# A change to a kernel

A Trainium2 kernel in raw Bass. Each change is traced through the code before it is run; then its result is given, and at the end why.

## The inputs

From the reference program:

~~~python
D_MODEL = 2048
BATCH = 1
SEQ = 256
DEPTH = 2
N_MIXERS = 2
N_RET_LAYERS = (DEPTH + 1) // 2
N_POOL_LAYERS = DEPTH // 2
EPS = 1e-6
N_RET_HEADS = 8
RET_QK_DIM = D_MODEL
RET_V_DIM = 2 * D_MODEL
RET_HEAD_QK = RET_QK_DIM // N_RET_HEADS
RET_HEAD_V = RET_V_DIM // N_RET_HEADS
RET_GATE_DIM = RET_V_DIM
RET_IN_COLS = 2 * RET_QK_DIM + RET_V_DIM + RET_GATE_DIM
RET_CHUNK = 128
ROPE_BASE = 10000.0
POOL_WIDTH = 2 * D_MODEL
POOL_WINDOWS = (2, 4, 8, 16)
POOL_GROUPS = len(POOL_WINDOWS)
POOL_GROUP_DIM = POOL_WIDTH // POOL_GROUPS
DEPTH_2 = 1
Q_BLOCK = 128
ROPE_THETA = 10000.0
NORM_EPS = 1e-6
MLA_HEADS = 8
MLA_NOPE_DIM = 128
MLA_ROPE_DIM = 64
MLA_V_DIM = 128
MLA_Q_LORA = 512
MLA_KV_LORA = 256
MLA_OUT = MLA_HEADS * MLA_V_DIM
DIFF_HEADS = 4
DIFF_HEAD_DIM = 128
DIFF_V_DIM = 2 * DIFF_HEAD_DIM
DIFF_W = DIFF_HEADS * 2 * DIFF_HEAD_DIM
DIFF_OUT = DIFF_HEADS * DIFF_V_DIM
MIX_WIDTH = MLA_OUT + DIFF_OUT
IN_WIDTH = sum(IN_SPLITS)
MEM_TOKENS = 256
X_HEADS = 4
def setup_inputs(seed=0):
    out = dict(first_inputs(seed))
    for name, value in second_inputs(seed + 1).items():
        if name != "x":
            out[name + "_2"] = value
    return out
def setup_inputs(seed=0):
    import zlib
    import numpy as np
    out = dict(_drawn_inputs(seed))
    spreads = {}
    factors = {'pool_b_grp': 5.028,
     'g_mix_2': 3.021,
     'g_q_lat_2': 8.0,
     'g_kv_lat_2': 8.0,
     'lambda_k1_2': 8.0,
     'g_diff_sub_2': 4.928,
     'g_xattn_2': 8.0,
     'g_mem_2': 8.0,
     'g_ffn_2': 4.295,
     'g_final_2': 2.738}
    for name, (base, spread) in spreads.items():
        noise = np.random.default_rng([zlib.crc32(name.encode()), seed]).standard_normal(out[name].shape)
        drawn = base * np.exp(spread * noise) if base else spread * noise
        out[name] = __import__('jax').numpy.asarray(drawn.astype(out[name].dtype))
    for name, factor in factors.items():
        out[name] = (out[name] * factor).astype(out[name].dtype)
    return out
~~~

## The kernel

This version passes the check below. Parts that the changes do not touch are left out, as marked.

~~~python
import math
from contextlib import ExitStack
import concourse.bass as bass
from concourse import mybir
import numpy as np
F32 = mybir.dt.float32
F32R = mybir.dt.float32r
I32 = mybir.dt.int32
ACT = mybir.ActivationFunctionType
ALU = mybir.AluOpType
AXX = mybir.AxisListType.X
P = 128
SEQ = 256
TT = SEQ // P
D = 2048
KT = D // P
NB = 512
UK = 4
RAW = 4
# ... lines 20 to 22 left out
RET_HEADS, RET_DK, RET_DV = 8, 256, 512
# ... lines 24 to 28 left out
MLA_HEADS, MLA_NOPE, MLA_ROPE, MLA_V = 8, 128, 64, 128
Q_LORA, KV_LORA = 512, 256
# ... lines 31 to 33 left out
COL_CKV, COL_DQ = Q_LORA, Q_LORA + KV_LORA + MLA_ROPE
CKV_N = KV_LORA + MLA_ROPE
# ... lines 36 to 43 left out
class Pos:
    def __init__(self, at, i=None, step=0):
        self.at, self.i, self.step = at, i, step
    def __add__(self, n):
        return Pos(self.at + n, self.i, self.step)
    def __sub__(self, n):
        return Pos(self.at - n, self.i, self.step)
    def __mod__(self, m):
        assert self.step % m == 0
        return self.at % m
    def __floordiv__(self, m):
        assert self.step % m == 0
        return Pos(self.at // m, self.i, self.step // m)
    def value(self, times=1, plus=0):
        v = self.at * times + plus
        return v if self.i is None else self.i * (self.step * times) + v
class Steps:
# ... lines 61 to 67 left out
    def enter(self, i, first, step):
        self.top, self.step = self.pos.at, step
        self.pos = Pos(self.top - first * step, i, step)
        self.start = self.pos.at
    def leave(self, turns):
        assert self.pos.at - self.start == self.step, (self.pos.at - self.start, self.step)
        self.pos = Pos(self.top + turns * self.step)
def build(nc, x, ret_norm, ret_w_in, ret_gn, ret_w_out, pool_norm, pool_w_in, pool_w_grp, pool_b_grp,
          pool_scale, pool_w_out, final_norm, mem, positions, g_mix, w_in, g_q_lat, w_uq, g_kv_lat,
          w_ukv, lambda_q1, lambda_k1, lambda_q2, lambda_k2, g_diff_sub, w_out, g_xattn, g_mem, w_xq,
          w_xk, w_xv, w_xo, g_ffn, w_gate, w_up, w_down, g_final,
          identity, ret_cos, ret_sin, decay, band, inv_freq, out):
    with ExitStack() as ctx:
        def sb(name, shape, dt=F32):
            return ctx.enter_context(nc.sbuf_tensor(name, shape, dt))
        def sem(name):
            return ctx.enter_context(nc.semaphore(name))
        def stage(*tensors):
            with ExitStack() as st:
                made = [st.enter_context(nc.sbuf_tensor(t[0], t[1], t[2] if len(t) > 2 else F32)) for t in tensors]
            return made
        raw = sb("raw", [P, RAW, 2, 2, NB])
        hi = sb("hi", [P, HS, 2, NB], F32R)
# ... lines 91 to 97 stand in the diff
        al = sb("al", [P, 8, SEQ], F32R)
        mh, ml = stage(("mh", [P, 8, SEQ], F32R), ("ml", [P, 8, SEQ], F32R))
        grow1, grow2, lamb, invb, ang, turns, arg = stage(
            ("grow1", [P, P]), ("grow2", [P, P]), ("lamb", [P, 4, P]), ("invb", [P, 96]),
            ("ang", [P, TT, 96]), ("turns", [P, 2, TT, 96]), ("arg", [P, 2, TT, 96]))
        sb("mix_place", [P, 2 * 8 * SEQ])
        ident = sb("ident", [P, P])
        gain1 = sb("gain1", [P, P])
        gain2 = sb("gain2", [P, P])
        gain_in = sb("gain_in", [P, KT])
        gain_df = sb("gain_df", [P, 2])
        gain_cur = sb("gain_cur", [P, 8])
        cos2 = sb("cos2", [P, TT, 96])
# ... lines 111 to 117 stand in the diff
        RS = stat[:, 12:14]
        RSK = stat[:, 14:16]
        R1 = stat[:, 16:18]
        R2 = stat[:, 18:20]
        RM = stat[:, 20:22]
        RQ = stat[:, 22:24]
        RKV = stat[:, 24:26]
        BN = stat[:, 26:38].rearrange("p (t s) -> p t s", t=TT)
        MV = stat[:, 38:46].rearrange("p (h t s) -> p h t s", h=2, t=TT)
        VR = stat[:, 46:50]
        GS = stat[:, 50:54]
        DS = stat[:, 54:62]
        DI = stat[:, 62:70]
        DR = stat[:, 70:78]
        MX = stat[:, 78:86].rearrange("p (n t) -> p n t", n=4)
        SUM = stat[:, 86:94].rearrange("p (n t) -> p n t", n=4)
# ... lines 134 to 138 left out
        POSF = stat[:, 110:112]
        TOP = stat[:, 112:114]
        HS2 = stat[:, 114:118].rearrange("p (t s) -> p t s", t=TT)
        DM, DM2 = stat[:, 118:120], stat[:, 120:122]
        posi = sb("posi", [P, TT], I32)
        rqn, rkn, rtmp, rqT, rkT, rv, rz, rg, dec, rcs = stage(
            ("rqn", [P, TT, NB]), ("rkn", [P, TT, NB]), ("rtmp", [P, 2, NB]), ("rqT", [P, 4, SEQ]),
            ("rkT", [P, 4, SEQ]), ("rv", [P, 2, TT, NB]), ("rz", [P, 2, TT, NB]),
            ("rg", [P, 2, TT, NB]), ("dec", [P, 2, SEQ]), ("rcs", [P, 2, TT, P]))
        sT = rkn[:, :, :].rearrange("p t n -> p (t n)")[:, 0:6 * P].rearrange("p (h c) -> p h c", h=2)
        un, pz, pg, bb, bnd = stage(
            ("un", [P, 2, TT, NB]), ("pz", [P, 2, TT, NB]), ("pg", [P, 2, TT, NB]), ("bb", [P, POOL_GW]),
            ("bnd", [P, 3 * P]))
        dqT, dkT, wn, wtmp, dvn, dp, dpT, ckn = stage(
            ("dqT", [P, 8, SEQ]), ("dkT", [P, 8, SEQ]), ("wn", [P, 2, TT, NB]), ("wtmp", [P, 2, NB]),
            ("dvn", [P, TT, 1024]), ("dp", [P, 2, 2, TT, SEQ]), ("dpT", [P, TT, SEQ]), ("ckn", [P, TT, CKV_N]))
# ... lines 155 to 163 stand in the diff
            ("xpT", [P, X_HEADS, TT, SEQ]))
        sg, fg, gfb = stage(("sg", [P, TT, NB]), ("fg", [P, TT, NB]), ("gfb", [P, D]))
        def bank(name):
            return ctx.enter_context(nc.psum_tensor(name, [P, NB], F32))
        pair = [[bank(f"job{p}{t}") for t in range(TT)] for p in range(2)]
        gbank = [bank(f"group{n}") for n in range(2)]
        abank = [bank(f"att{n}") for n in range(2)]
        raw_landed = [sem(f"raw_landed{n}") for n in range(RAW)]
        hi_ready, lo_ready, half_used = sem("hi_ready"), sem("lo_ready"), sem("half_used")
        drained = [sem("drained0"), sem("drained1")]
        group_filled, group_hi, group_done = sem("group_filled"), sem("group_hi"), sem("group_done")
        att_filled, att_read = sem("att_filled"), sem("att_read")
        ident_in = sem("ident_in")
        mem_in, x_in = ([sem(f"{n}_in{c}") for c in range(4)] for n in ("mem", "x"))
        gains0_in = sem("gains0_in")
        gains2_in, gains1_in, tab_in, rcs_in = sem("gains2_in"), sem("gains1_in"), sem("tab_in"), sem("rcs_in")
# ... lines 180 to 184 left out
        rope_arg, rope_ready, roped, w_roped, m_roped = (
            sem("rope_arg"), sem("rope_ready"), sem("roped"), sem("w_roped"), sem("m_roped"))
# ... lines 187 to 191 left out
        def ret_at(i):
            if i is None:
# ... lines 194 to 198 left out
        def pool_at(i):
            if i is None:
# ... lines 201 to 204 left out
        WU, WJ, WG, WQ = OUT2_U + 8, OUT2_J + 4, OUT2_G + 12, OUT2_Q + 12
        W_COLS = [COL_DQ + NB * n for n in (0, 2, 1, 3, 4, 5)] + [0, COL_CKV]
        DP_G, CQ_G, CKV_G, KR_G = (WG + 8, WG + 9, WG + 10, WG + 13), WG + 11, WG + 14, WG + 15
# ... lines 208 to 210 left out
        MU, MJ, MG = WU + 32, WJ + 8, WG + 16
        TQ_G, TK_G, DO_G = (MG, MG + 2, MG + 4, MG + 7), (MG + 10, MG + 12, MG + 14, MG + 15), (MG + 6, MG + 9, MG + 11, MG + 13)
# ... lines 213 to 223 left out
        def ffn_at(i):
            if i is None:
# ... lines 226 to 237 left out
        def _(sp):
            def load(U, src, k=UK, n=NB):
                if not (U.i is None and U.at < RAW):
                    sp.wait_ge(lo_ready, U.value(2, -2 * RAW + 2))
                dst = raw[:, U % RAW].rearrange("p a b n -> p (a b) n")
                if n > NB:
                    dst = raw[:, U % RAW].rearrange("p a b n -> p a (b n)")
                sp.dma_start(dst[:, 0:k, 0:n], src).then_inc(raw_landed[U % RAW], 16)
            def rows(w, k0, col, n=NB, k=UK):
# ... lines 247 to 249 left out
            def columns(dst, src, c):
                return dst[:, :, NB * c:NB * (c + 1)], src[0].rearrange("(t p) d -> p t d", p=P)[:, :, NB * c:NB * (c + 1)]
# ... lines 252 to 266 left out
            def ret_turn(i, first):
                U, _, _, _, A = ret_at(None if first else i)
                h = 0 if first else i
                for c in range(2):
                    for u in range(4):
                        if first and c == 0:
                            sp.dma_start(*columns(X, x, u)).then_inc(x_in[u], 16)
                            if u == 0:
                                sp.dma_start(ident[:, :], identity).then_inc(ident_in, 16)
                        load(U + (4 * c + u), rows(w_ret, 512 * u, h * NB + D * c))
# ... lines 277 to 283 left out
                if not first:
                    for j in range(4):
                        for u in range(2):
                            load(U + (2 * j + u), rows(w_ro, h * 1024 + (512 * u - 1024), NB * j))
                    U = U + 8
                for c in range(2):
                    for j in range(2):
                        for u in range(4):
                            load(U + (8 * c + 4 * j + u), rows(w_ret, 512 * u, h * 1024 + (2 * D + 2 * D * c + NB * j)))
# ... lines 293 to 295 left out
            for j in range(4):
                for u in range(2):
                    load(Pos(OUT1_U + 2 * j + u), rows(w_ro, (RET_PAIRS - 1) * 1024 + 512 * u, NB * j))
            def pool_turn(i, first):
                U, J, _, _ = pool_at(None if first else i)
                g = 0 if first else i
                for c in range(2):
                    for j in range(2):
                        for u in range(4):
                            load(U + (8 * c + 4 * j + u), rows(w_pi, 512 * u, g * POOL_GW + (2 * D * c + NB * j)))
# ... lines 306 to 310 left out
                if not first:
                    for j in range(4):
                        for u in range(2):
                            load(U + (2 * j + u), rows(w_po, g * POOL_GW + (512 * u - POOL_GW), NB * j))
                    U = U + 8
                for j in range(2):
                    for u in range(2):
                        load(U + (2 * j + u), rows(w_grp, g * POOL_GW + 512 * u, NB * j))
# ... lines 319 to 322 left out
            for j in range(4):
                for u in range(2):
                    load(Pos(OUT2_U + 2 * j + u), rows(w_po, (POOL_GROUPS - 1) * POOL_GW + 512 * u, NB * j))
            for j, col in enumerate(W_COLS):
                n = CKV_N if j == 7 else NB
                for u in range(4):
                    load(Pos(WU + 4 * j + u), rows(w_in[0], 512 * u, col, n), n=n)
            for j in range(4):
                load(Pos(MU + j), rows(w_uq[0], 0, 384 * j, 384), n=384)
            for u in range(2):
                load(Pos(MU + 4 + u), rows(w_ukv[0], 0, 2 * NB * u, 2 * NB, k=2), k=2, n=2 * NB)
            for j in range(4):
                for u in range(2):
                    load(Pos(OUTD_U + 2 * j + u), rows(w_out[0], MLA_HEADS * MLA_V + 512 * u, NB * j))
            sp.wait_ge(group_filled, DO_G[3] + 1)
            for c in range(4):
                sp.dma_start(*columns(memn, mem, c)).then_inc(mem_in[c], 16)
            for n, (j, u) in enumerate(OUT3_ORDER):
                load(Pos(OUT3_U + n), rows(w_out[0], 512 * u, NB * j))
            for n, w in enumerate((w_xq, w_xk, w_xv)):
                for u in range(4):
                    load(Pos(XU + 4 * n + u), rows(w[0], 512 * u, 0))
            for j in range(4):
                load(Pos(OUT4_U + j), rows(w_xo[0], 0, NB * j))
            def ffn_turn(i, first):
                U = ffn_at(None if first else i)[0]
                c = 0 if first else i
                for u in range(4):
                    load(U + u, rows(w_gate[0], 512 * u, c * NB))
# ... lines 352 to 355 left out
                if not first:
                    for j in range(4):
                        load(U + j, rows(w_down[0], c * NB - NB, NB * j))
                    U = U + 4
                for u in range(4):
                    load(U + u, rows(w_up[0], 512 * u, c * NB))
# ... lines 362 to 364 left out
            for j in range(4):
                load(Pos(DOWN_U + j), rows(w_down[0], (FC - 1) * NB, NB * j))
            out_v = out[0].rearrange("(t p) d -> p t d", p=P)
            for c in range(4):
                for t in range(TT):
                    cols = slice(NB * c, NB * (c + 1))
# ... lines 371 to 374 left out
        def _(act):
            counted = Steps(act, squares)
            def sum_of_squares(src, n, to):
                if counted.pos.at:
                    counted.wait()
                counted.mark(act.activation(junk[:, 0:n], src, ACT.Square, accum_out=to))
            def split_hi(U, n=NB, halves=(0, 1), across=False):
                act.wait_ge(raw_landed[U % RAW], (U // RAW).value(16, 16))
                for h in halves:
                    if not (U.i is None and U.at * 2 + h < HS):
                        act.wait_ge(half_used, U.value(2, h - HS + 1))
                    src = raw[:, U % RAW, :, h, :] if across else raw[:, U % RAW, h, :, 0:n]
                    act.activation(hi[:, (U.at * 2 + h) % HS, :, 0:n], src, ACT.Copy).then_inc(hi_ready, 1)
            def group_split(G, dst, k, gain=None, col=0):
                act.wait_ge(group_filled, G.value(plus=1))
                b = gbank[G % 2]
                if gain is None:
                    act.activation(dst[:, k:k + 2, :], b[:, :].rearrange("p (k s) -> p k s", k=2),
                                   ACT.Copy).then_inc(group_hi, 1)
                else:
                    act.activation(dst[:, k, :], b[:, 0:SEQ], ACT.Copy, scale=gain[:, col:col + 1])
                    act.activation(dst[:, k + 1, :], b[:, SEQ:2 * SEQ], ACT.Copy,
                                   scale=gain[:, col + 1:col + 2]).then_inc(group_hi, 1)
            def drain(J, U_end, dst, scale, func=ACT.Copy, n=NB):
                wait_job(act, U_end)
                for t in range(TT):
                    ins = act.activation(dst(t), pair[J % 2][t][:, 0:n], func, scale=scale[:, t:t + 1])
                ins.then_inc(drained[J % 2], 1)
            def square(src, c):
                for t in range(TT):
                    sum_of_squares(src[:, t, NB * c:NB * (c + 1)], NB, SQ[:, t, c:c + 1])
            def root(dst, src, n):
                act.wait_ge(inverse, n)
                act.activation(dst, src, ACT.Sqrt).then_inc(rms_ready, 1)
# ... lines 409 to 575 left out
            for j in range(2, 8):
                J = Pos(WJ + j - 1)
                for u in range(4):
                    split_hi(Pos(WU + 4 * j + u), n=CKV_N if j == 7 else NB)
# ... lines 580 to 597 left out
            def drain_queries(j):
                if j >= 2:
                    act.wait_ge(group_filled, TQ_G[j - 2] + 2)
                drain(Pos(MJ + j), Pos(MU + j + 1), lambda t: qn[:, j % 2, t, :], RQ, n=384)
            def drain_keys(j):
                J = Pos(MJ + 4 + j)
                act.wait_ge(half_used, 2 * (MU + 4) + j + 1)
                if j >= 1:
                    act.wait_ge(group_filled, TK_G[j - 1] + 1)
                for t in range(TT):
                    b = pair[J % 2][t][:, :].rearrange("p (h c) -> p h c", h=2)
                    act.activation(kn[:, t], b[:, :, 0:MLA_NOPE], ACT.Copy, scale=RKV[:, t:t + 1])
                    ins = act.activation(vm[:, t, 256 * j:256 * (j + 1)].rearrange("p (h c) -> p h c", h=2),
                                         b[:, :, MLA_NOPE:MLA_NOPE + MLA_V], ACT.Copy, scale=RKV[:, t:t + 1])
# ... lines 612 to 614 left out
            drain(Pos(WJ + 7), Pos(WU + 32), lambda t: ckn[:, t, :], RS, n=CKV_N)
            wait_drained(act, Pos(WJ + 7))
            for t in range(TT):
                sum_of_squares(ckn[:, t, 0:KV_LORA], KV_LORA, SQ[:, t, 0:1])
# ... lines 619 to 639 left out
            for n in range(11):
# ... lines 641 to 648 left out
                if n < MLA_HEADS:
                    softmax_exp(LA + n, 8 + n, mp[:, n % 2], (MLA_NOPE + MLA_ROPE) ** -0.5)
# ... lines 651 to 725 left out
        def _(dve):
# ... lines 727 to 730 left out
            def split_lo(U, n=NB, halves=(0, 1), across=False):
                for h in halves:
                    dve.wait_ge(hi_ready, U.value(2, h + 1))
                    if not (U.i is None and U.at * 2 + h < LS):
                        dve.wait_ge(half_used, U.value(2, h - LS + 1))
                    src = raw[:, U % RAW, :, h, :] if across else raw[:, U % RAW, h, :, 0:n]
                    dve.tensor_tensor(lo[:, (U.at * 2 + h) % LS, :, 0:n], src,
                                      hi[:, (U.at * 2 + h) % HS, :, 0:n].bitcast(F32), ALU.subtract).then_inc(lo_ready, 1)
            def group_low(G, Q, dst, high, k, gain=None, col=0):
                dve.wait_ge(group_hi, Q.value(plus=1))
                b = gbank[G % 2]
                if gain is None:
                    dve.tensor_tensor(dst[:, k:k + 2, :], b[:, :].rearrange("p (k s) -> p k s", k=2),
                                      high[:, k:k + 2, :].bitcast(F32), ALU.subtract).then_inc(group_done, 1)
                else:
                    for n in range(2):
                        ins = dve.scalar_tensor_tensor(
# ... lines 748 to 756 stand in the diff
                    xs = X[:, t, NB * c:NB * (c + 1)]
                    ins = dve.tensor_tensor(xs, pair[J % 2][t][:, :], xs, ALU.add)
                ins.then_inc(drained[J % 2], 1)
            def invert(n, width=D, sums=4, eps=EPS):
                dve.wait_ge(squares, SQUARES[n])
                then(dve.tensor_reduce(SS, SQ[:, :, 0:sums], AXX, ALU.add))
                then(dve.tensor_scalar(TOP, SS, 1.0 / width, eps, ALU.mult, ALU.add))
                dve.reciprocal(MS, TOP).then_inc(inverse, 1)
            def turn_two(G, Q, c, gain, col):
                for k in range(2):
                    g = 2 * c + k
                    group_low(G + g, Q + g, xl, xh, 2 * g, gain, col + 2 * g)
            def turn_tail(U, J, G, Q, gain, col, units, ahead, crossed=0):
                for n in range(4 * units + 4):
                    if n >= ahead:
                        split_lo(U + n)
# ... lines 773 to 800 left out
            def sine_argument(n, part, shift):
                then(dve.tensor_scalar(turns[:, n], ang[:, :, :], 1.0 / TWO_PI, part, ALU.mult, ALU.add))
                then(dve.tensor_scalar(turns[:, n], turns[:, n], ROUND, None, ALU.add))
                then(dve.tensor_scalar(turns[:, n], turns[:, n], -ROUND, None, ALU.add))
                then(dve.scalar_tensor_tensor(arg[:, n], turns[:, n], -PI_A, ang[:, :, :], ALU.mult, ALU.add))
                then(dve.scalar_tensor_tensor(arg[:, n], turns[:, n], -PI_B, arg[:, n], ALU.mult, ALU.add))
                then(dve.scalar_tensor_tensor(arg[:, n], turns[:, n], -PI_C, arg[:, n], ALU.mult, ALU.add))
                then(dve.tensor_scalar(arg[:, n], arg[:, n], shift, PI_SAFE, ALU.add, ALU.min))
                return dve.tensor_scalar(arg[:, n], arg[:, n], -PI_SAFE, None, ALU.max)
            def lambda_sums():
                for n in range(2):
                    then(dve.tensor_tensor(lamb[:, 2 * n, :], lamb[:, 2 * n, :], lamb[:, 2 * n + 1, :], ALU.mult))
                    ins = dve.tensor_reduce(LSUM[:, n:n + 1], lamb[:, 2 * n, :], AXX, ALU.add)
                ins.then_inc(lam_sums, 1)
            def minus_lambda():
                dve.wait_ge(lam_exp, 1)
                then(dve.tensor_tensor(NLAM, LEXP[:, 1:2], LEXP[:, 0:1], ALU.subtract))
                then(dve.tensor_scalar(NLAM, NLAM, -LAMBDA_INIT, None, ALU.add))
            def rope_tile(qn_, t):
# ... lines 820 to 823 left out
                for n in range(2):
                    cs = rcs[:, n, t, :].unsqueeze(1).broadcast_to([P, 4, P])
# ... lines 826 to 828 left out
                dve.tensor_tensor(v[:, :, 0], m[:, 0, :, 0], m[:, 1, :, 1], ALU.subtract)
                ins = dve.tensor_tensor(v[:, :, 1], m[:, 0, :, 1], m[:, 1, :, 0], ALU.add)
# ... lines 831 to 839 left out
            def head_out(hd, A):
# ... lines 841 to 846 left out
                dve.tensor_tensor(HS2, both[:, :, 0, 1:3], both[:, :, 1, 1:3], ALU.add)
                then(dve.tensor_tensor(DM, both[:, :, 0, 1], both[:, :, 1, 1], ALU.subtract))
                dve.tensor_scalar(MV[:, hd, :, 0], HS2[:, :, 0], 0.5, None, ALU.mult)
                then(dve.scalar_tensor_tensor(DM2, DM, 0.25, DM, ALU.mult, ALU.mult))
                then(dve.scalar_tensor_tensor(MV[:, hd, :, 1], HS2[:, :, 1], 1.0 / RET_DV, DM2, ALU.mult, ALU.add))
                for t in range(TT):
                    dve.tensor_scalar(rg[:, hd, t, :], b[t][:, :], MV[:, hd, t, 0:1], None, ALU.subtract).then_inc(att_read, 1)
            def ret_turn(i, first):
# ... lines 855 to 900 left out
                for k in range(2):
                    group_copy(G + k, rqT[:, 2 * k:2 * k + 2, :])
# ... lines 903 to 907 left out
                for k in range(2):
                    group_copy(G + (2 + k), rkT[:, 2 * k:2 * k + 2, :])
# ... lines 910 to 931 left out
                then(dve.tensor_scalar(VR.rearrange("p (h t) -> p h t", h=2), MV[:, :, :, 1], EPS, None, ALU.add))
# ... lines 933 to 951 left out
            def group_out(r, J, U_end, JZ):
                wait_job(dve, U_end)
                wait_drained(dve, JZ)
                for t in range(TT):
                    ins = dve.tensor_tensor(pg[:, r, t, :], pair[J % 2][t][:, :], bb[:, NB * r:NB * (r + 1)], ALU.add)
# ... lines 957 to 1012 left out
            for k in range(4):
                group_low(Pos(OUT2_G + k), Pos(OUT2_Q + k), al, ah, 2 * k, gain_cur, 2 * k)
                if k == 1:
                    group_out(1, Pos(OUT2_J - 1), Pos(OUT2_U), Pos(OUT2_J - 3))
            turn_tail(Pos(OUT2_U), Pos(OUT2_J), Pos(OUT2_G + 4), Pos(OUT2_Q + 4), gain_in, 0, 2, 2)
            split_lo(Pos(WU + 4))
            invert(3)
            split_lo(Pos(WU + 5))
            dve.wait_ge(rms_ready, 3)
            dve.wait_ge(fn_in, 16)
            for c in range(4):
                for t in range(TT):
                    xs = X[:, t, NB * c:NB * (c + 1)]
                    ins = dve.scalar_tensor_tensor(xs, xs, R1[:, t:t + 1], fnb[:, NB * c:NB * (c + 1)], ALU.mult, ALU.mult)
                ins.then_inc(x_renewed, 1)
            split_lo(Pos(WU + 6))
            invert(4)
# ... lines 1030 to 1046 stand in the diff
                then(rope2(src[:, 0:1], slice(0, 1), 4, 64, 0, wtmp))
                rope2(src[:, 1:2], slice(1, 2), 4, 64, 0, wtmp).then_inc(w_roped, 1)
            def softmax_max(A, n, scale):
                dve.wait_ge(att_filled, A + 1)
                then(dve.tensor_reduce(MX[:, n % 4, :], abank[A % 2][:, :].rearrange("p (t k) -> p t k", t=TT), AXX, ALU.max))
                dve.tensor_scalar(MX[:, n % 4, :], MX[:, n % 4, :], -scale, None, ALU.mult).then_inc(maxes, 1)
            def softmax_norm(A, n, p):
                dve.wait_ge(att_read, A + 1)
                then(dve.reciprocal(RP[:, n % 4, :], SUM[:, n % 4, :]))
                for t in range(TT):
                    ins = dve.tensor_scalar(p[:, t, :], p[:, t, :], RP[:, n % 4, t:t + 1], None, ALU.mult)
                return ins
            def diff_max(h):
                for c in range(2):
                    softmax_max(DA + S_AT[h] + c, 2 * h + c, DIFF_D ** -0.5)
            def diff_probs(h):
                p = dp[:, h % 2]
                then(softmax_norm(DA + S_AT[h], 2 * h, p[:, 0]))
                n = (2 * h + 1) % 4
                dve.wait_ge(att_read, DA + S_AT[h] + 2)
                then(dve.reciprocal(RP[:, n, :], SUM[:, n, :]))
                then(dve.tensor_scalar(RL, RP[:, n, :], NLAM, None, ALU.mult))
                for t in range(TT):
                    ins = dve.scalar_tensor_tensor(p[:, 0, t, :], p[:, 1, t, :], RL[:, t:t + 1], p[:, 0, t, :], ALU.mult, ALU.add)
                ins.then_inc(probs, 1)
            def turned_block(j):
# ... lines 1073 to 1078 stand in the diff
                for u in range(4):
                    split_lo(Pos(WU + 4 * j + u), n=CKV_N if j == 7 else NB)
                    at = (j, u)
                    if u == 0 and j <= 5:
                        turned_block(j - 2)
                    if at in ((4, 1), (4, 3), (6, 0), (7, 0)):
                        diff_max({(4, 1): 0, (4, 3): 1, (6, 0): 2, (7, 0): 3}[at])
                    if u == 1 and j <= 4:
                        rope_block(j - 1)
                    if at in ((4, 2), (5, 0), (6, 1), (7, 1)):
                        diff_probs(j - 4)
                    if at in ((5, 1), (6, 0), (7, 0)):
                        group_copy(Pos(DP_G[j - 5]), dpT[:, :, :])
            for k in range(2):
                group_low(Pos(CQ_G + k), Pos(CQ_Q + k), ml, mh, 2 * k, gain2, G_QL + 2 * k)
            invert(5, Q_LORA, 1)
# ... lines 1095 to 1104 stand in the diff
                group_low(Pos(DO_G[h]), Pos(DO_Q + h), al, ah, 2 * h, gain_df, 0)
            split_lo(Pos(MU), n=384)
# ... lines 1107 to 1118 stand in the diff
            dve.reciprocal(DI, DI).then_inc(inverse, 1)
            split_lo(Pos(MU + 3), n=384)
            turned_queries(0)
            rope_queries(1)
            dve.wait_ge(rms_ready, 7)
            for h in range(DIFF_HEADS):
                for t in range(TT):
                    o = don[:, t, DIFF_V * h:DIFF_V * (h + 1)]
                    ins = dve.tensor_scalar(o, o, DR[:, TT * h + t:TT * h + t + 1], None, ALU.mult)
                ins.then_inc(o_scaled, 1)
            split_lo(Pos(MU + 4), halves=(0,), across=True)
            turned_queries(1)
            rope_queries(2)
            split_lo(Pos(MU + 4), halves=(1,), across=True)
            turned_queries(2)
            diff_low(0)
            rope_queries(3)
# ... lines 1136 to 1141 left out
            for n in range(11):
# ... lines 1143 to 1150 left out
                if 2 <= n < MLA_HEADS + 2:
                    h = n - 2
                    group_copy(Pos(LG + 3 * (h // 2) + h % 2), mpT[:, :, :])
                if n < MLA_HEADS:
                    softmax_max(LA + n, 8 + n, (MLA_NOPE + MLA_ROPE) ** -0.5)
                if 1 <= n <= MLA_HEADS:
                    softmax_norm(LA + n - 1, 8 + n - 1, mp[:, (n - 1) % 2]).then_inc(probs, 1)
# ... lines 1158 to 1170 left out
            for k in range(2):
                group_copy(Pos(XQ_G + k), xqT[:, 2 * k:2 * k + 2, :])
# ... lines 1173 to 1175 left out
            for k in range(2):
                group_copy(Pos(XK_G + k), xkT[:, 2 * k:2 * k + 2, :])
# ... lines 1178 to 1189 left out
            for h in range(X_HEADS):
                group_copy(Pos(XLG + h), xpT[:, h])
# ... lines 1192 to 1254 left out
        def _(pe):
            def unit(U, J, oh, ol, k0, start=False, stop=False, n=NB, groups=None, halves=(0, 1), between=None):
                if start and not (J.i is None and J.at < 2):
                    pe.wait_ge(drained[J % 2], (J // 2).value())
                for h in halves:
                    if h and between is not None:
                        between()
                    if groups is not None:
                        pe.wait_ge(group_done, (groups[h] if isinstance(groups, tuple) else groups + h).value(plus=1))
                    H = U.at * 2 + h
                    first, last = start and h == halves[0], stop and h == halves[-1]
                    pe.wait_ge(hi_ready, U.value(2, h + 1))
                    for k in range(2):
                        for t in range(TT):
                            kt, ts = k0 + 2 * h + k, slice(P * t, P * (t + 1))
                            o, w = pair[J % 2][t][:, 0:n], hi[:, H % HS, k, 0:n]
                            pe.matmul(o, oh[:, kt, ts], w, start=first and k == 0, stop=False)
                            pe.matmul(o, ol[:, kt, ts], w, start=False, stop=False)
                    pe.wait_ge(lo_ready, U.value(2, h + 1))
                    for k in range(2):
                        for t in range(TT):
                            kt, ts = k0 + 2 * h + k, slice(P * t, P * (t + 1))
                            ins = pe.matmul(pair[J % 2][t][:, 0:n], oh[:, kt, ts], lo[:, H % LS, k, 0:n],
                                            start=False, stop=last and k == 1)
                    ins.then_inc(half_used, 1)
            def group_free(G):
                if not (G.i is None and G.at < 2):
# ... lines 1282 to 1293 stand in the diff
                    turn(G + g, lambda t, c: src(t)[:, c0 + P * (2 * g + c):c0 + P * (2 * g + c + 1)])
            def turn_x(G, c):
                turn_block(G + 2 * c, lambda t: X[:, t, :], NB * c)
            pe.wait_ge(ident_in, 16)
            pe.wait_ge(gains0_in, 16)
            pe.transpose(abank[0][:, 0:KT], grow1[0:KT, :], ident[0:KT, 0:KT]).then_inc(att_filled, 1)
            for c in range(2):
                pe.wait_ge(x_in[c], 16)
                turn_x(Pos(0), c)
            def turn_gains():
                pe.wait_ge(gains1_in, 16 * 4)
                n = G_FN + KT
                pe.transpose(abank[1][:, 0:n], grow1[0:n, :], ident[0:n, 0:n]).then_inc(att_filled, 1)
                pe.wait_ge(gains2_in, 16 * 7)
                pe.wait_ge(att_read, 1)
                n = G_DF + 2
                pe.transpose(abank[0][:, 0:n], grow2[0:n, :], ident[0:n, 0:n]).then_inc(att_filled, 1)
# ... lines 1311 to 1326 left out
            def ret_turn(i, first):
# ... lines 1328 to 1359 left out
                pe.wait_ge(group_done, (G + 4).value())
# ... lines 1361 to 1399 left out
            def pool_mix(G, c):
                for g in range(2):
                    group_free(G + g)
                    for n in range(2):
                        b = gbank[(G + g) % 2]
                        ch = slice(P * (2 * g + n), P * (2 * g + n + 1))
                        pe.matmul(b[:, SEQ * n:SEQ * (n + 1)], un[:, c, 0, ch], bnd[:, 0:SEQ], start=True, stop=False)
                        ins = pe.matmul(b[:, SEQ * n + P:SEQ * (n + 1)], un[:, c, 1, ch], bnd[:, SEQ:3 * P], start=False, stop=True)
                    ins.then_inc(group_filled, 1)
# ... lines 1409 to 1467 left out
            def turn_probs(G, n, p):
                pe.wait_ge(probs, n + 1)
                turn(G, lambda t, c: p[:, t, P * c:P * (c + 1)])
            def diff_values(h):
                pe.wait_ge(group_done, DP_G[h] + 1)
# ... lines 1473 to 1481 left out
            def behind_input(j, u):
                if u == 3 and j <= 4:
                    pe.wait_ge(w_roped, j)
                    turn_block(Pos(WG + 2 * (j - 1)), lambda t: wn[:, (j - 1) % 2, t, :])
                at = (j, u)
                if at == (4, 0):
                    pe.wait_ge(group_done, WG + 4)
                    diff_scores(0)
                elif at == (4, 2):
                    diff_scores(1)
                elif at == (5, 0):
                    turn_diff_probs(0)
                elif at == (5, 2):
                    wait_drained(pe, Pos(WJ + 4))
                    diff_values(0)
                elif at == (5, 3):
                    pe.wait_ge(group_done, WG + 8)
                    diff_scores(2)
                    turn_diff_probs(1)
                elif at == (6, 1):
                    diff_values(1)
                elif at == (6, 3):
                    diff_scores(3)
                    turn_diff_probs(2)
                elif at == (7, 1):
                    wait_drained(pe, Pos(WJ + 5))
                    diff_values(2)
                elif at == (7, 2):
                    wait_drained(pe, Pos(WJ + 6))
                    turn_block(Pos(CQ_G), lambda t: cqn[:, t, :])
                elif at == (7, 3):
                    turn_diff_probs(3)
            for j in range(1, 8):
                for u in range(4):
                    unit(Pos(WU + 4 * j + u), Pos(WJ + j), xh, xl, 4 * u, start=u == 0, stop=u == 3, n=CKV_N if j == 7 else NB)
                    behind_input(j, u)
# ... lines 1518 to 1524 stand in the diff
            def turn_diff_out(h):
                pe.wait_ge(o_scaled, h + 1)
                turn(Pos(DO_G[h]), lambda t, c: don[:, t, DIFF_V * h + P * c:DIFF_V * h + P * (c + 1)])
            for j in range(4):
                unit(Pos(MU + j), Pos(MJ + j), mh, ml, 0, start=True, stop=True, n=384, groups=Pos(CQ_G))
                if j == 0:
                    diff_values(3)
                elif j == 1:
# ... lines 1533 to 1542 stand in the diff
            for j in range(4):
                h = j % 2
                unit(Pos(MU + 4 + j // 2), Pos(MJ + 4 + j), mh, ml, 4 - 2 * h, start=True, stop=True, halves=(h,))
                if j < 2:
                    turn_queries(2 + j)
                else:
                    turn_keys(j - 2)
                turn_diff_out(j)
            def mla_score(h, b):
# ... lines 1552 to 1558 stand in the diff
                    ins = pe.matmul(b[:, SEQ * t:SEQ * (t + 1)], xqT[:, h, P * t:P * (t + 1)], xkT[:, h, :], start=True, stop=True)
                return ins
            def head_score(A, h, score):
                a = Pos(A + h)
                att_free(a)
                score(h, abank[a % 2]).then_inc(att_filled, 1)
            def head_probs(G, n, h, p):
                turn_probs(Pos(G + 3 * (h // 2) + h % 2), n + h, p[:, h % 2])
            def head_values(G, h, pT, v):
                pe.wait_ge(group_done, G + 3 * (h // 2) + h % 2 + 1)
                out_g = Pos(G + 3 * (h // 2) + 2)
                for kk in range(TT):
                    ins = pe.matmul(gbank[out_g % 2][:, SEQ * (h % 2):SEQ * (h % 2 + 1)], v(h, kk), pT[:, kk, :],
                                    start=kk == 0, stop=kk == 1)
                if h % 2:
                    ins.then_inc(group_filled, 1)
            def behind_output(n):
                if 2 <= n < MLA_HEADS + 2:
                    head_values(LG, n - 2, mpT, lambda h, kk: vm[:, kk, MLA_V * h:MLA_V * (h + 1)])
                if 0 <= n < 2:
                    turn_keys(n + 2)
                if 1 <= n <= MLA_HEADS:
                    head_probs(LG, 4, n - 1, mp)
                if n + 1 < MLA_HEADS:
                    if n % 2:
                        pe.wait_ge(group_done, TK_G[(n + 1) // 2] + 1)
# ... lines 1585 to 1597 left out
            for n, U in enumerate((XKU, XVU)):
                for u in range(4):
# ... lines 1600 to 1610 left out
                    elif n == 1 and u in (1, 2):
                        pe.wait_ge(group_done, XK_G + 2)
# ... lines 1613 to 1617 left out
            for h in range(X_HEADS):
                out_g = Pos(XLG + 4 + h // 2)
                pe.wait_ge(group_done, XLG + max(h, 2 + h // 2) + 1)
                for kk in range(TT):
                    ins = pe.matmul(gbank[out_g % 2][:, SEQ * (h % 2):SEQ * (h % 2 + 1)], xv[:, kk, X_D * h:X_D * (h + 1)],
                                    xpT[:, h, kk, :], start=kk == 0, stop=kk == 1)
                if h % 2:
                    ins.then_inc(group_filled, 1)
            pe.wait_ge(group_done, XLG + 6)
# ... lines 1627 to 1656 left out
def shape_constants():
    import numpy as np
    f = np.float32
    half = RET_DK // 2
    inv = (f(10000.0) ** (-np.arange(half, dtype=f) / f(half))).astype(f)
# ... lines 1662 to 1672 left out
    inv2 = [f(10000.0) ** (-np.arange(0, d, 2, dtype=f) / f(d)) for d in (DIFF_D, MLA_ROPE)]
# ... lines 1674 to 1696 left out
~~~

## The check

Each version is built for the chip and then run in the instruction-level simulator with its race detector on. The run must end, and the outputs must be finite and agree with the reference within bounds. A version can fail by a data race, a semaphore race, a deadlock, NaN or inf, wrong values, a read of memory that it has not written, or a refusal by the build. The simulator fills memory that was never written with NaN and refuses most reads of bytes that still belong to an earlier tile.

## Change 1, to the kernel above

~~~diff
--- before.py
+++ after.py
@@ -91,7 +91,7 @@
         lo = sb("lo", [P, LS, 2, NB], F32R)
         X = sb("X", [P, TT, D])
         xh, xl = stage(("xh", [P, KT, SEQ], F32R), ("xl", [P, KT, SEQ], F32R))
-        qnT, qrT, knT, vm = stage(("qnT", [P, 8, SEQ]), ("qrT", [64, 8, SEQ]), ("knT", [P, 8, SEQ]),
+        qnT, qrT, knT, vm = stage(("qnT", [P, 8, SEQ]), ("qrT", [P, 4, SEQ]), ("knT", [P, 8, SEQ]),
                                   ("vm", [P, TT, 1024]))
         sb("operand_place", [P, 2 * KT * SEQ])
         ah = sb("ah", [P, 8, SEQ], F32R)
@@ -111,7 +111,8 @@
         sin2 = sb("sin2", [P, TT, 96])
         stat = sb("stat", [P, 128])
         junk = sb("junk", [P, NB])
-        krT = sb("krT", [64, SEQ])
+        krT = sb("krT", [P, 2, SEQ])
+        krp = sb("krp", [P, TT, 3 * MLA_ROPE])
         SQ = stat[:, 0:8].rearrange("p (t c) -> p t c", t=TT)
         SS = stat[:, 8:10]
         MS = stat[:, 10:12]
@@ -155,9 +156,9 @@
         cqn = dqT[:, 0:4, :].rearrange("p a s -> p (a s)").rearrange("p (t n) -> p t n", t=TT)
         don = wn[:, :, :, :].rearrange("p a t n -> p (a t n)").rearrange("p (t n) -> p t n", t=TT)
         fnb = dqT[:, :, :].rearrange("p a s -> p (a s)")
-        mp, qn, mtmp, kn, mpT = stage(
+        mp, qn, mtmp, kn, mpT, qrp = stage(
             ("mp", [P, 2, TT, SEQ]), ("qn", [P, 2, TT, 384]), ("mtmp", [P, 2, TT * 2 * MLA_ROPE]),
-            ("kn", [P, TT, 2, P]), ("mpT", [P, TT, SEQ]))
+            ("kn", [P, TT, 2, P]), ("mpT", [P, TT, SEQ]), ("qrp", [P, 2, TT, P]))
         xqn, xqT, xkn, xkT, memn, xv, xp, xpT = stage(
             ("xqn", [P, TT, NB]), ("xqT", [P, X_HEADS, SEQ]), ("xkn", [P, TT, NB]), ("xkT", [P, X_HEADS, SEQ]),
             ("memn", [P, TT, D]), ("xv", [P, TT, X_HEADS * X_D]), ("xp", [P, X_HEADS, TT, SEQ]),
@@ -748,9 +749,9 @@
                             dst[:, k + n, :], b[:, SEQ * n:SEQ * (n + 1)], gain[:, col + n:col + n + 1],
                             high[:, k + n, :].bitcast(F32), ALU.mult, ALU.subtract)
                     ins.then_inc(group_done, 1)
-            def group_copy(G, dst, rows=P):
+            def group_copy(G, dst):
                 dve.wait_ge(group_filled, G.value(plus=1))
-                dve.tensor_copy(dst, gbank[G % 2][0:rows, :].rearrange("p (k s) -> p k s", k=2)).then_inc(group_done, 1)
+                dve.tensor_copy(dst, gbank[G % 2][:, :].rearrange("p (k s) -> p k s", k=2)).then_inc(group_done, 1)
             def accumulate(J, U_end, c):
                 wait_job(dve, U_end)
                 for t in range(TT):
@@ -1030,17 +1031,18 @@
             split_lo(Pos(WU + 7))
             dve.wait_ge(rms_ready, 4)
             dve.tensor_tensor(RS, R1, R2, ALU.mult).then_inc(rs_both, 1)
-            def rope2(src, tiles, n, half, c0, tmp):
+            def rope2(src, tiles, n, half, c0, tmp, dst=None):
                 T = tiles.stop - tiles.start
                 v = src.rearrange("p t n (a c) -> p t n a c", a=2)
+                w = v if dst is None else dst.rearrange("p t n (a c) -> p t n a c", a=2)
                 m = [tmp[:, s, 0:T * n * 2 * half].rearrange("p (t n a c) -> p t n a c", t=T, a=2, c=half) for s in range(2)]
                 for s, table in enumerate((cos2, sin2)):
                     cs = table[:, tiles, c0:c0 + half].unsqueeze(2).broadcast_to([P, T, n, half])
                     for a in range(2):
                         ins = dve.tensor_tensor(m[s][:, :, :, a], v[:, :, :, a], cs, ALU.mult)
                 then(ins)
-                dve.tensor_tensor(v[:, :, :, 0], m[0][:, :, :, 0], m[1][:, :, :, 1], ALU.subtract)
-                return dve.tensor_tensor(v[:, :, :, 1], m[0][:, :, :, 1], m[1][:, :, :, 0], ALU.add)
+                dve.tensor_tensor(w[:, :, :, 0], m[0][:, :, :, 0], m[1][:, :, :, 1], ALU.subtract)
+                return dve.tensor_tensor(w[:, :, :, 1], m[0][:, :, :, 1], m[1][:, :, :, 0], ALU.add)
             def rope_block(j):
                 wait_drained(dve, Pos(WJ + j))
                 src = wn[:, j % 2].rearrange("p t (n c) -> p t n c", n=4)
@@ -1073,6 +1075,7 @@
                 for n in range(2):
                     k = 4 * (j // 2) + 2 * n
                     group_copy(Pos(WG + 2 * j + n), (dkT if j % 2 else dqT)[:, k:k + 2, :])
+            dve.memset(krp[:, :, :], 0.0)
             dve.wait_ge(rope_ready, 1)
             rope_block(0)
             for j in range(2, 8):
@@ -1095,10 +1098,12 @@
             def rope_queries(j):
                 wait_drained(dve, Pos(MJ + j))
                 v = qn[:, j % 2].rearrange("p t (h c) -> p t h c", h=2)[:, :, :, MLA_NOPE:]
-                rope2(v, slice(0, TT), 2, 32, 64, mtmp).then_inc(m_roped, 1)
+                rope2(v, slice(0, TT), 2, 32, 64, mtmp,
+                      dst=qrp[:, j % 2].rearrange("p t (h c) -> p t h c", h=2)).then_inc(m_roped, 1)
             def turned_queries(j):
                 group_copy(Pos(TQ_G[j]), qnT[:, 2 * j:2 * j + 2, :])
-                group_copy(Pos(TQ_G[j] + 1), qrT[:, 2 * j:2 * j + 2, :], rows=64)
+                dve.wait_ge(group_filled, TQ_G[j] + 2)
+                dve.tensor_copy(qrT[:, j, :], gbank[(TQ_G[j] + 1) % 2][:, 0:SEQ]).then_inc(group_done, 1)
             def turned_keys(j):
                 group_copy(Pos(TK_G[j]), knT[:, 2 * j:2 * j + 2, :])
             def diff_low(h):
@@ -1107,12 +1112,12 @@
             group_copy(Pos(DP_G[3]), dpT[:, :, :])
             split_lo(Pos(MU + 1), n=384)
             wait_drained(dve, Pos(WJ + 7))
-            rope2(ckn[:, :, KV_LORA:CKV_N].unsqueeze(2), slice(0, TT), 1, 32, 64, wtmp).then_inc(w_roped, 1)
+            rope2(ckn[:, :, KV_LORA:CKV_N].unsqueeze(2), slice(0, TT), 1, 32, 64, wtmp,
+                  dst=krp[:, :, MLA_ROPE:2 * MLA_ROPE].unsqueeze(2)).then_inc(w_roped, 1)
             invert(6, KV_LORA, 1)
             split_lo(Pos(MU + 2), n=384)
             group_low(Pos(CKV_G), Pos(CKV_Q), ml, mh, 4, gain2, G_KVL)
-            dve.wait_ge(group_filled, KR_G + 1)
-            dve.tensor_copy(krT[:, :], gbank[KR_G % 2][0:64, 0:SEQ]).then_inc(group_done, 1)
+            group_copy(Pos(KR_G), krT[:, :, :])
             rope_queries(0)
             dve.wait_ge(squares, SQUARES[7])
             then(dve.tensor_scalar(DI, DS, 1.0 / DIFF_V, 1e-5, ALU.mult, ALU.add))
@@ -1282,12 +1287,12 @@
                     pe.wait_ge(group_done, G.value(plus=-1))
             def att_free(A):
                 pe.wait_ge(att_read, A.value(plus=-1))
-            def turn(G, src, rows=P):
+            def turn(G, src):
                 group_free(G)
                 for c in range(2):
                     for t in range(TT):
                         at = SEQ * c + P * t
-                        ins = pe.transpose(gbank[G % 2][0:rows, at:at + P], src(t, c), ident[:, :])
+                        ins = pe.transpose(gbank[G % 2][:, at:at + P], src(t, c), ident[:, :])
                 ins.then_inc(group_filled, 1)
             def turn_block(G, src, c0=0, n=2):
                 for g in range(n):
@@ -1518,7 +1523,11 @@
             def turn_queries(j):
                 pe.wait_ge(m_roped, j + 1)
                 turn(Pos(TQ_G[j]), lambda t, c: qn[:, j % 2, t, 192 * c:192 * c + MLA_NOPE])
-                turn(Pos(TQ_G[j] + 1), lambda t, c: qn[:, j % 2, t, 192 * c + MLA_NOPE:192 * (c + 1)], rows=64)
+                G = Pos(TQ_G[j] + 1)
+                group_free(G)
+                for t in range(TT):
+                    ins = pe.transpose(gbank[G % 2][:, P * t:P * (t + 1)], qrp[:, j % 2, t, :], ident[:, :])
+                ins.then_inc(group_filled, 1)
             def turn_keys(j):
                 wait_drained(pe, Pos(MJ + 4 + j))
                 turn(Pos(TK_G[j]), lambda t, c: kn[:, t, c, :])
@@ -1533,10 +1542,7 @@
                     wait_drained(pe, Pos(WJ + 7))
                     turn(Pos(CKV_G), lambda t, c: ckn[:, t, P * c:P * (c + 1)])
                     pe.wait_ge(w_roped, 5)
-                    group_free(Pos(KR_G))
-                    for t in range(TT):
-                        ins = pe.transpose(gbank[KR_G % 2][0:64, P * t:P * (t + 1)], ckn[:, t, KV_LORA:CKV_N], ident[:, :])
-                    ins.then_inc(group_filled, 1)
+                    turn(Pos(KR_G), lambda t, c: krp[:, t, MLA_ROPE * (1 - c):MLA_ROPE * (3 - c)])
                 else:
                     turn_queries(j - 2)
             pe.wait_ge(group_done, CKV_G + 1)
@@ -1552,7 +1558,7 @@
                 for t in range(TT):
                     o, q = b[:, SEQ * t:SEQ * (t + 1)], slice(P * t, P * (t + 1))
                     pe.matmul(o, qnT[:, h, q], knT[:, h, :], start=True, stop=False)
-                    ins = pe.matmul(o, qrT[:, h, q], krT[:, :], start=False, stop=True)
+                    ins = pe.matmul(o, qrT[:, h // 2, q], krT[:, h % 2, :], start=False, stop=True)
                 return ins
             def x_score(h, b):
                 for t in range(TT):
~~~

### Trace

1. Hunks in order.
   - `qrT` goes from `[64, 8, SEQ]` to `[P, 4, SEQ]` in the stage laid over `operand_place`, which moves `knT` and `vm`.
   - `krT` becomes `[P, 2, SEQ]`, and `krp` `[P, TT, 192]` is new and permanent.
   - `qrp` `[P, 2, TT, P]` is appended to the `mp, qn, mtmp, kn, mpT` stage.
   - `group_copy` loses `rows`.
   - `rope2` gains `dst`.
   - A memset of `krp` is added.
   - `rope_queries` writes `qrp`, and `turned_queries` copies one SEQ column block into `qrT[:, j, :]`.
   - Key rope writes the middle of `krp`, and `group_copy(KR_G)` fills `krT`.
   - `turn` loses `rows`, and `turn_queries` does two transposes of `qrp`.
   - The `KR_G` turn reads two windows of `krp`.
   - The score matmul takes `qrT[:, h // 2]` and `krT[:, h % 2]`.

2. Packing arithmetic. `qrp[:, j%2, t, :]` holds head 2j in columns 0..63 and head 2j+1 in 64..127. Its transpose puts head 2j on partitions 0..63 and head 2j+1 on 64..127. For c=0 the key window is `krp[64:192]`, so rope data is on rows 0..63 and zeros below. For c=1 it is `krp[0:128]`, so zeros come first and rope data sits on 64..127. Head 0 uses `qrT[:,0]` with `krT[:,0]`, head 5 uses `qrT[:,2]` with `krT[:,1]`, and head 7 uses `qrT[:,3]` with `krT[:,1]`. The unwanted head meets zeros, so the product is right.

3. Shapes in `rope2`. `qrp[:, j%2]` rearranged gives `[P, 2, 2, 64]`, and then `a=2` gives c=32. This matches the halves of `m`. The key destination `krp[:, :, 64:128].unsqueeze(2)` is `[P, 2, 1, 64]`. Both match, and every operand is SBUF fp32 on all partitions.

4. Is `krp` fully written before PE reads it? The memset stands before `rope_block(0)`. The key rope follows much later on the same VectorE queue, with `then` waits between, and increments `w_roped` to 5. PE has `pe.wait_ge(w_roped, 5)` before the turn. The borders 0:64 and 128:192 hold 0.0.

5. Group counts. `turn` still increments `group_filled` once for `KR_G`, and `group_copy` increments `group_done` once. The `TQ_G[j]+1` group has one `group_free`, one increment, the wait `TQ_G[j] + 2` and one `group_done`. Only columns 0:256 of that bank are written, and only `[:, 0:SEQ]` is read. The counts agree with the old ones.

6. The `operand_place` stage: qnT 8192 + qrT 4096 + knT 8192 + vm 8192 = 28672 bytes, under 32768. `knT` now starts at 12288, over the tail of `xh` rather than only `xl`. The last printed unit reading `xh`/`xl` before the MLA is WU+31. `drain_keys` waits for `half_used` at MU+4, which is later. No conflict appears there.

7. The top stages share one base, because `stage` releases its tensors on return. Where does `qrp` land? mp is 2·2·256·4 = 4096, at 0..4096. qn is 2·2·384·4 = 6144, to 10240. mtmp is 2048, to 12288. kn is 2048, to 14336. mpT is 2048, to 16384. `qrp` is 2048, at 16384..18432.
   In the differential stage dqT is 0..8192, dkT is 8192..16384 and wn is 16384..24576. The old MLA stage ended exactly where `wn` begins, and the new buffer lies on its first 2048 bytes.

8. Is `wn` dead by then? As rope blocks it is, but `don` is a view of it: `[P, TT, 1024]` from byte 16384. `don[:, 0, 0:256]` (head 0, t=0) is 16384..17408, exactly `qrp[:, 0]`. `don[:, 0, 256:512]` (head 1, t=0) is 17408..18432, exactly `qrp[:, 1]`. `don` is alive until `turn_diff_out(h)` has transposed it, on PE in the second MU loop. The ACT writes into `don` are left out, but `diff_values(0)` and `(1)` feed them during j=5 and 6.

9. VectorE by hand. `rope_queries(0)` writes 16384..17408, destroying head 0 t=0. `turned_queries(0)` then waits `TQ_G[0]+2`, so PE has finished with `qrp[:,0]`. `rope_queries(1)` writes 17408..18432 and raises `m_roped` to 2. Then `dve.wait_ge(rms_ready, 7)` comes, and the scaling loop rewrites `don` in place, h=1, t=0 included. That write covers `qrp[:,1]`.

10. Who reads `qrp[:,1]`? PE's `turn_queries(1)`, after unit MU+3, waits `m_roped, 2` and reads bytes 17408..18432. Does anything hold the VectorE scaling back until that read ends? VectorE's wait for this group, in `turned_queries(1)`, stands after the scaling. The only other route is `rms_ready` 7, raised by an ACT root. Of ACT's printed waits, `drain_queries(3)` is the one on `TQ_G[1] + 2`, while `drain_queries(2)` covers only `TQ_G[0]`. ACT's placement of that root is left out. The reciprocal on `DI` feeding it is issued before `split_lo(MU + 3)`, so no printed line ties it to the PE transpose. The scaling and the transpose therefore stand as an unordered write and read.

11. Even with a lucky order, `rope_queries(2)` rewrites `qrp[:,0]` after head 0 was scaled. PE does `turn_queries(2)` (waiting `m_roped` 3) and only then `turn_diff_out(0)`. Head 0's t=0 transpose thus takes roped queries instead of differential output. `rope_queries(3)` does the same to head 1 before `turn_diff_out(1)`. These are finite but wrong on every schedule.

12. Space. The permanent growth is 1024 + 1536 = 2560 bytes. `qrp` adds nothing, since its stage reaches 18432 against 49664 for the differential one. HS and LS are in omitted lines, so the full total cannot be formed. A refusal remains a small possibility.

13. Weighing. The packed rope operands are sound, but `qrp` aliases live `don`. Wrong values are certain if the run reaches the comparison. The race detector works during the run and would meet the PE read of `qrp[:,1]` against the VectorE scaling of `don` head 1 first, unless the hidden ACT order happens to cover it. The forecast is a data race, with wrong values as the alternative.

Verdict before the run: it fails with a data race (chance of passing: 3 in 100).

### Result

The version read memory that it had not written, or went out of bounds.

~~~text
RuntimeError: Attempt to read data for sbuf tensor wn (id: 59) accessed memory that's potentially conflicting with
  - qrp (line 87, 
~~~

## Trying a fix

Steps 7 and 8 hold this fault: `qrp` lies on the live `don`, a view of `wn` (id 59). The cut message pairs those two; its line 87 is `qrp`'s allocation in `stage`. `wtmp`, idle after the key rope, can hold `qrp` without more space.

~~~diff
--- before.py
+++ after.py
@@ -157,7 +157,8 @@
         don = wn[:, :, :, :].rearrange("p a t n -> p (a t n)").rearrange("p (t n) -> p t n", t=TT)
         fnb = dqT[:, :, :].rearrange("p a s -> p (a s)")
-        mp, qn, mtmp, kn, mpT, qrp = stage(
+        qrp = wtmp[:, 0, :].rearrange("p (j t c) -> p j t c", j=2, t=TT)
+        mp, qn, mtmp, kn, mpT = stage(
             ("mp", [P, 2, TT, SEQ]), ("qn", [P, 2, TT, 384]), ("mtmp", [P, 2, TT * 2 * MLA_ROPE]),
-            ("kn", [P, TT, 2, P]), ("mpT", [P, TT, SEQ]), ("qrp", [P, 2, TT, P]))
+            ("kn", [P, TT, 2, P]), ("mpT", [P, TT, SEQ]))
         xqn, xqT, xkn, xkT, memn, xv, xp, xpT = stage(
             ("xqn", [P, TT, NB]), ("xqT", [P, X_HEADS, SEQ]), ("xkn", [P, TT, NB]), ("xkT", [P, X_HEADS, SEQ]),
~~~

`qrp` now takes bytes 24576 to 26624, clear of `don`. The last printed use of `wtmp` is the key rope, earlier on VectorE. `memn` covers these bytes only after `DO_G[3]` fills, behind PE's last `qrp` transposes. Counts stay and no space is added. The risks are a left-out use of `wtmp`, or a second fault in the moved `knT` and `vm`, which the first error would have hidden. Chance of passing: 87 in 100.

The patched version passed the check.

The pass confirms that `qrp` can share `wtmp` without touching live `don`; the patched version was not run on a chip. The patch cures the fault and keeps the packing. It gives up only independent storage: `qrp` must stay behind the key rope's last use of this scratch. That `wtmp` is idle afterwards rested partly on left-out lines. `wtmp[:, 1]` would be another place of the right size.

## Why change 1 failed

The stated check decides: most reads, under the old name, of bytes that another tensor has taken over are refused. Before the change, `rope2` wrote in place in `qn`, and that stage ended where `wn` begins. A chip would be harmed too, as the code settles: block 0's roped queries would be scaled in place of head 0's t=0 output, and `rope_queries(2)` would overwrite them before `turn_diff_out(0)` (not run).

The trace in hindsight. Steps 7 and 8 hold and decide the case. Step 9 stopped short: it treated the scaling loop as a write only. Its `tensor_scalar(o, o, ...)` also reads `o`, after the `qrp` write and on the same queue, so a foreign read is certain once that loop is reached.

Step 11 rightly adds the later overwrites, but head 0's t=0 output is already lost at `rope_queries(0)`, and the in-place read meets that damage before PE's transpose does. The cut message does not name the reading instruction, and the ACT reads of `don` are left out, so one of them may have been refused even earlier.

Step 13 ranked the possible race of step 10 above this and never applied the stated refusal of another tile's bytes. The failing run stopped at a refused read, so it does not settle that race. The patched version removes both it and the overwrites of step 11, because `qrp` and `don` no longer share bytes.

To carry over. When a buffer is appended to a staged overlay, compute its byte range against every live view in the sibling stages. Then look for the first read under the old name after the new write, counting the source of in-place operations as reads.
